# A change to a kernel

A Trainium2 kernel in raw Bass. Each change is traced through the code before it is run; then its result is given, and at the end why.

## The inputs

From the reference program:

~~~python
D_MODEL = 1024
BATCH = 1
SEQ = 512
DEPTH = 1
HEAD_DIM = 64
MIX_WIDTH = D_MODEL
NSA_WIDTH = MIX_WIDTH // 2
DSA_WIDTH = MIX_WIDTH - NSA_WIDTH
NSA_HEADS = NSA_WIDTH // HEAD_DIM
NSA_KV_HEADS = 2
NSA_KV_W = NSA_KV_HEADS * HEAD_DIM
DSA_HEADS = DSA_WIDTH // HEAD_DIM
DSA_KV_HEADS = 2
DSA_KV_W = DSA_KV_HEADS * HEAD_DIM
IDX_HEADS = 4
IDX_DIM = 64
CMP_BLOCK = 32
CMP_STRIDE = 16
CMP_HIDDEN = 256
SEL_BLOCK = 64
SEL_TOPN = 16
WINDOW = 512
DSA_TOPK_MAX = 256
ROPE_THETA = 10000.0
EPS = 1e-6
Q_BLOCK = 128
SEL_Q_BLOCK = 64
NEG = -1e30
FORCE = 1e6
ATTN_SCALE = HEAD_DIM ** -0.5
IN_WIDTHS = (NSA_WIDTH, NSA_KV_W, NSA_KV_W, NSA_KV_W, NSA_KV_W, NSA_KV_W, NSA_KV_W,
             3 * NSA_HEADS, NSA_WIDTH,
             DSA_WIDTH, DSA_KV_W, DSA_KV_W, IDX_HEADS * IDX_DIM, IDX_DIM, IDX_HEADS, DSA_WIDTH)
IN_COLS = sum(IN_WIDTHS)
DEPTH_2 = 2
CTX_LEN = 256
GRID_W = 64
N_MOD = 9
GROUP_W = 256
MIX_W = 4 * GROUP_W
FNET_HEADS = 4
FNET_HD = GROUP_W // FNET_HEADS
def setup_inputs(seed=0):
    out = dict(first_inputs(seed))
    for name, value in second_inputs(seed + 1).items():
        if name != "x":
            out[name + "_2"] = value
    return out
def setup_inputs(seed=0):
    import zlib
    import numpy as np
    out = dict(_drawn_inputs(seed))
    spreads = {}
    factors = {'norm_gain': 8.0,
     'nsa_q_gain': 8.0,
     'nsa_kc_gain': 30.849,
     'nsa_ks_gain': 8.0,
     'nsa_kw_gain': 8.0,
     'cmp_pe_k': 8.0,
     'cmp_k_b1': 29.246,
     'cmp_pe_v': 11.666,
     'cmp_v_b1': 64.0,
     'dsa_q_gain': 8.0,
     'dsa_k_gain': 8.0,
     'ctx_2': 200.0,
     'c_ctx_2': 66.968,
     'g_q_2': 200.0,
     'w_uq_2': 23.048,
     'g_kv_2': 200.0,
     'g_sgu_2': 200.0,
     'b_sgu_2': 200.0,
     's_pool_2': 175.488,
     'g_ffn2_2': 115.296,
     'b_ada_2': 5.333,
     'g_ffn1_2': 8.0,
     'w13_ffn1_2': 5.049,
     'w2_ffn1_2': 5.227,
     'g_mix_2': 19.602,
     'w_fnet_2': 64.0,
     'w_sgu_2': 3.789,
     'w_pool_2': 3.756,
     'w_ukv_2': 8.0}
    for name, (base, spread) in spreads.items():
        noise = np.random.default_rng([zlib.crc32(name.encode()), seed]).standard_normal(out[name].shape)
        drawn = base * np.exp(spread * noise) if base else spread * noise
        out[name] = jnp.asarray(drawn.astype(out[name].dtype))
    for name, factor in factors.items():
        out[name] = (out[name] * factor).astype(out[name].dtype)
    return out
~~~

## The kernel

This version passes the check below. Parts that the changes do not touch are left out, as marked.

~~~python
from contextlib import ExitStack, contextmanager
from itertools import count
import concourse.bass as bass
from concourse import mybir
P = 128
SERIAL = count()
F32 = mybir.dt.float32
F32R = mybir.dt.float32r
ALU = mybir.AluOpType
ACT = mybir.ActivationFunctionType
AX_X = mybir.AxisListType.X
D = 1024
KT = D // P
SEQ = 512
QT = SEQ // P
# ... lines 16 to 58 left out
TOK = SEQ + CTX
# ... lines 60 to 64 left out
GW = 256
MH = 4
QK_NOPE, QK_ROPE, V_HD = 64, 32, 64
QKW = QK_NOPE + QK_ROPE
Q_RANK, KV_RANK = 192, 128
# ... lines 70 to 76 left out
SPANS = [(0, SEQ), (SEQ, TOK)]
RING_W = 2048
class Tally:
    def __init__(self, sem, n=0):
        self.sem, self.n = sem, n
class Chain:
    def __init__(self, tally):
        self.t = tally
        self.eng = None
    def on(self, eng):
        self.eng = eng
        return self
    def mark(self, ins):
        ins.then_inc(self.t.sem, 1)
        self.t.n += 1
        return self.t.n
    def wait(self, n):
        self.eng.wait_ge(self.t.sem, n)
    def link(self, ins):
        self.wait(self.mark(ins))
class Core:
    def __init__(self, nc, ctx):
        self.nc, self.ctx = nc, ctx
        self.sems = {}
    def sb(self, name, shape, dt=F32):
        return self.ctx.enter_context(self.nc.sbuf_tensor(name, shape, dt))
    def tally(self, name):
        if name not in self.sems:
            self.sems[name] = Tally(self.ctx.enter_context(self.nc.semaphore(name)))
        return self.sems[name]
    def keep_warm(self, n, bank):
        for _ in range(n):
            self.nc.tensor.matmul(self.PS[:, bank, 0:P], self.ident[:], self.ident[:], start=True, stop=True)
@contextmanager
def scope(nc):
    with ExitStack() as st:
        yield lambda name, shape, dt=F32: st.enter_context(nc.sbuf_tensor(f"{name}_{next(SERIAL)}", shape, dt))
class Ring:
    def __init__(self, c, sb=None):
# ... lines 116 to 123 left out
        self.rounded = c.tally("w_rounded").sem
# ... lines 125 to 128 left out
        self.ahead = False
# ... lines 130 to 146 left out
        at = slice(m * RING_W // 2, (m + 1) * RING_W // 2)
# ... lines 148 to 189 left out
    c.PS = c.ctx.enter_context(nc.psum_tensor("PS", [P, 8, 512], F32))
    c.dve = Chain(c.tally("dve_step"))
    c.act = Chain(c.tally("act_step"))
    c.step = 0
# ... lines 194 to 196 left out
        def _(sp):
            sp.dma_start(c.ident[:], dram["identity"]).then_inc(const_in.sem, 16)
            sp.wait_ge(const_in.sem, 16)
        @block.vector
        def _(dve):
            nc.vector.memset(c.ones[:], 1.0 / D).then_inc(c.tally("w_split").sem, 2)
            nc.vector.memset(c.ones1[:], 1.0).then_inc(c.tally("w_used").sem, 2)
            nc.vector.memset(c.eps[:], EPS).then_inc(c.tally("psum_drained").sem, 2)
class Operand:
    def __init__(self, c, sb, n, tag, made=False):
        self.c, self.n = c, n
        self.hi, self.lo = sb(f"x_hi_{tag}", [P, KT, n], F32R), sb(f"x_lo_{tag}", [P, KT, n], F32R)
        self.ready = c.tally("x_ready")
        self.r0 = self.ready.n
        self.made = made
# ... lines 212 to 214 left out
        first, self.made = not self.made, True
        return first
    def wait(self, pe, k):
        pe.wait_ge(self.ready.sem, self.r0 + k + 1)
# ... lines 219 to 228 left out
        self.spans, self.gains, self.shifts = spans, gains, shifts
        self.sq, self.normed = normed, normed
# ... lines 231 to 279 left out
    def __init__(self, c, room, n_tok=TOK):
        self.nc, self.hT = c.nc, c.hT[:, :, 0:n_tok]
        self.total, self.sq = room[:, 0, 0:n_tok], room[:, 1:3, 0:n_tok]
        self.squared, self.added = c.tally("n_squared"), c.tally("n_added")
        self.b = {t: t.n for t in (self.squared, self.added)}
        self.squared.n += KT
        self.added.n += KT - 1
# ... lines 287 to 298 left out
    def __init__(self, c, sb, total, inv, banks, n_tok=TOK):
# ... lines 300 to 302 left out
        flat = c.PS[:].rearrange("p b n -> p (b n)")
        self.wide = flat[:, banks[2] * 512:banks[2] * 512 + n_tok]
        self.summed, self.rooted, self.spread, self.kept = (c.tally(n) for n in ("n_summed", "n_rooted", "v_spread", "v_kept"))
# ... lines 306 to 310 left out
        c, b, bank = self.c, self.b, self.banks
# ... lines 312 to 321 left out
    def scalar(self, act, meanwhile):
        c, b = self.c, self.b
        c.nc.scalar.activation(self.warm[:], c.eps[:], ACT.Sqrt)
        act.wait_ge(self.summed.sem, b[self.summed] + 1)
        c.nc.scalar.activation(self.roots[:], c.PS[:, self.banks[0], 0:2 * self.tt:2], ACT.Sqrt, bias=c.eps[:]).then_inc(self.rooted.sem, 1)
        meanwhile()
# ... lines 328 to 341 left out
    def __init__(self, c, sb, x, n, tag):
        super().__init__(c, sb, n, tag)
        self.x = x
        self.rounded = c.tally("x_rounded")
        self.b0 = self.rounded.n
        self.rounded.n += KT
    def wait_hi(self, pe, k):
        pe.wait_ge(self.rounded.sem, self.b0 + k + 1)
    def scalar(self, act, meanwhile):
        for k in range(KT):
            self.c.nc.scalar.activation(self.hi[:, k], self.x[:, k], ACT.Copy).then_inc(self.rounded.sem, 1)
            if k == 1:
                meanwhile()
# ... lines 355 to 361 left out
def opening(x, pe, products_of, finish, parts=(None,)):
# ... lines 363 to 398 left out
def project_rows(c, ring, x, w, col0, n_cols, tiles, out, after=None, beside=None, share=None):
    nc = c.nc
    hi, lo = x.hi, x.lo
# ... lines 402 to 406 left out
    for t0 in range(0, len(tiles), 4):
# ... lines 408 to 508 left out
    ring.ahead = after is not None
# ... lines 510 to 524 left out
    gain_in, squared, rooted, scaled, turned, rounded, split = (
        c.tally("lf_" + n).sem for n in ("gain_in", "squared", "rooted", "scaled", "turned", "rounded", "split"))
    with scope(nc) as sb:
        room = c.hT.rearrange("p k n -> p (k n)")
        rows, gain, sq = room[:, 0:QT * D].rearrange("p (t n) -> p t n", t=QT), room[:, QT * D:QT * D + D], room[:, QT * D + D:QT * D + 2 * D]
        ss, inv = sb("x_ss", [P, QT]), sb("x_inv", [P, QT])
        with nc.Block() as block:
            @block.sync
            def _(sp):
                for t in range(QT):
                    sp.dma_start(rows[:, t, :], dram["x"][t * P:(t + 1) * P, :]).then_inc(loaded[t], 16)
                    if t == 0:
                        sp.dma_start(gain, dram["norm_gain"]).then_inc(gain_in, 16)
                ring.load_ahead(sp, c.step, after)
# ... lines 539 to 588 left out
    ring.ahead = True
class TopK:
    ROUNDS = [(t, r) for t in range(1, QT) for r in range(TOPK // 8)]
    def __init__(self, c, scores, at, top):
        self.c, self.scores, self.at, self.top = c, scores, at, top
        self.done = 0
# ... lines 595 to 604 left out
def project_first(c, sb, ring, x, T, Q, KK, KL, Vx, rows, w1k, pe_t, tri, wi, topk, dram, share):
    nc = c.nc
    hi, lo = x.hi, x.lo
# ... lines 608 to 613 left out
    normed = [n for n in rotated if COL_TILES[n][0] in GAINED]
    tab_in, squared, summed, rooted, inverted, spread = (c.tally("fp_" + n).sem for n in ("tab_in", "squared", "summed", "rooted", "inverted", "spread"))
# ... lines 616 to 619 left out
    turned, stacked, split_done, key_ones = (c.tally("fp_" + n).sem for n in ("turned", "stacked", "split_done", "key_ones"))
    room = c.hT.rearrange("p k n -> p (k n)")
    X = room[:, 0:3 * SEQ].rearrange("p (q n) -> p q n", q=3)
    XS, A, sq = (room[:, i * SEQ:(i + 2) * SEQ].rearrange("p (q n) -> p q n", q=2) for i in (3, 5, 7))
    scored, relu, added, weighted = (c.tally("ix_" + n).sem for n in ("scored", "relu", "added", "weighted"))
    items = [(t, h) for t in range(1, QT) for h in range(IDX_HEADS)]
    R = [rows[:, m % 4, ROFF["z_n"] + SEQ // 2:ROFF["z_n"] + SEQ] if m < 4 else rows[:, m % 4, ROFF["z_d"]:ROFF["z_d"] + SEQ]
         for m in range(len(items))]
    cos, sin = sb("rot_cos", [P, SEQ]), sb("rot_sin", [P, SEQ])
# ... lines 629 to 910 left out
    ring.ahead = False
def compress(c, rows, T, KKc, KLc, Vc, topk, pe_t, tabs, w1k, gates, dram, share):
    nc = c.nc
# ... lines 914 to 920 stand in the diff
    with scope(nc) as sb:
        w1v = sb("cmp_w1", [P, NJ, CMP_HIDDEN])
# ... lines 923 to 926 left out
        cos, sin = sb("cmp_cos", [CMP_PAD, HD]), sb("cmp_sin", [CMP_PAD, HD])
        room = c.hT.rearrange("p k n -> p (k n)")
        S = room[:, 0:4 * SEQ].rearrange("p (i g n) -> p i g n", i=2, g=GROUPS)
        G = room[:, 4 * SEQ:8 * SEQ].rearrange("p (i j g c) -> p i j g c", i=2, j=NJ, g=GROUPS)
# ... lines 931 to 934 left out
        kraw, sq, A, B = (sb("cmp_" + x, [CMP_PAD, GROUPS, HD]) for x in ("kraw", "sq", "a", "b"))
        ss, rt, inv = (sb("cmp_" + x, [CMP_PAD, GROUPS]) for x in ("ss", "rt", "inv"))
        with nc.Block() as block:
            @block.sync
            def _(sp):
                for i, x in enumerate("kv"):
                    sp.dma_start(b1[:, i], dram[f"cmp_{x}_b1"]).then_inc(small_in, 16)
# ... lines 942 to 1029 left out
            def _(pool):
                nc.gpsimd.memset(G[:, :, :, :, N_CMP:CMP_PAD], 0.0).then_inc(zeroed, 1)
                pool.wait_ge(zeroed, 1)
                nc.gpsimd.memset(KLc[HD:HD + 4].bitcast(F32), 1.0).then_inc(zeroed, 1)
                pool.wait_ge(zeroed, 2)
                nc.gpsimd.memset(Vc[:], 1.0).then_inc(zeroed, 1)
            @block.vector
            def _(dve):
# ... lines 1038 to 1066 left out
                for a in range(2):
                    lo, hi = a * 32, a * 32 + 32
# ... lines 1069 to 1073 left out
                last.then_inc(normed, 1)
# ... lines 1075 to 1078 left out
                dve.wait_ge(kmoved, 1)
                ch.link(nc.vector.tensor_tensor(KLc[0:HD].rearrange("p g c -> p (g c)"), c.PS[0:HD, 4, 0:GROUPS * CMP_PAD],
                                                KKc[0:HD].rearrange("p g c -> p (g c)").bitcast(F32), ALU.subtract))
# ... lines 1082 to 1087 stand in the diff
        self.tiles = 1 if branch == "cmp" else t + 1
        self.keys = CMP_PAD if branch == "cmp" else (t + 1) * P
        self.head0 = HEAD_AT["q_d"] if branch == "dsa" else HEAD_AT["q_n"]
# ... lines 1091 to 1094 left out
def attend_first(c, sb, rows, O, Q, KK, KL, KKc, KLc, Vx, Vc, topk, tri, tabs, gates, dram, share):
    nc = c.nc
    order = [(t, b) for t in (3, 2, 0, 1) for b in (("cmp", "sel", "win", "dsa") if t == 0 else ("cmp", "sel", "win"))]
    units = [FirstUnit(t, b) for t, b in order + [(t, "dsa") for t in range(1, QT)]]
    n_units = len(units)
    rounds_at = [2, 4, 5, 1, 5, 5, 0, 0, 0, 0, 0, 1]
# ... lines 1101 to 1108 stand in the diff
    Mx = sb("row_max", [P, 3, GROUPS, 68])
    E = sb("exp_t", [P, 3, 512])
    OT = sb("o_turned", [66, GROUPS, 512])
# ... lines 1112 to 1114 left out
    chosen_mask = sb("chosen", [P, 9 * P], F32R)
    co, tmp = sb("co", [P, 2, HEADS]), sb("o_tmp", [P, 2, HEADS, HD])
# ... lines 1117 to 1120 left out
    items = [(i, g, kt) for i, u in enumerate(units) for g in range(GROUPS) for kt in range(u.tiles)]
    def wait_bank(pe, n):
        if n >= 2:
            pe.wait_ge(maxed, n - 1)
# ... lines 1125 to 1129 left out
    with nc.Block() as block:
        @block.sync
        def _(sp):
            ring = Ring(c)
            ring.load_ahead(sp, c.step, cols_step(ring, dram["w_out"], ALL_TILES))
            for i in range(n_units):
                share.load(sp, i)
        @block.tensor
        def _(pe):
# ... lines 1139 to 1168 left out
            def score(n):
                i, g, kt = items[n]
# ... lines 1171 to 1174 left out
                k_hi, k_lo = (KKc[:, g, keys], KLc[0:68, g, keys]) if u.branch == "cmp" else (KK[:, u.kv + g, keys], KL[0:68, u.kv + g, keys])
# ... lines 1176 to 1325 left out
        def _(dve):
# ... lines 1327 to 1351 left out
            def finish(i):
# ... lines 1353 to 1378 left out
            for i in range(n_units):
                k = units[i + 3].row_items if i + 3 < n_units else 0
                ahead = 2 * k // (first[i + 1] - first[i])
# ... lines 1382 to 1392 left out
                    maxes(i + 3, left, after)
                else:
                    for m in mine:
# ... lines 1396 to 1408 stand in the diff
    b = {t: t.n for t in (scored, masked, expd, turned, weighed, drained)}
# ... lines 1410 to 1417 stand in the diff
    first = [0]
    for u in units:
# ... lines 1420 to 1422 left out
    def s_ps(i, lo, hi):
        return c.PS[:].rearrange("p b n -> p (b n)")[:, s_banks[i % 2] * 512 + lo:s_banks[i % 2] * 512 + hi]
# ... lines 1425 to 1430 stand in the diff
        @block.tensor
        def _(pe):
            def score(i):
                u = units[i]
                if i >= 2:
# ... lines 1436 to 1442 stand in the diff
                pe.wait_ge(expd.sem, b[expd] + i + 1)
                if p >= NPT:
                    pe.wait_ge(moved[(p - NPT) % 2].sem, bm[(p - NPT) % 2] + (p - NPT) // 2 + 1)
# ... lines 1446 to 1448 left out
                last.then_inc(turned.sem, 1)
            def weigh(p):
                i, a, n = pieces[p]
                u = units[i]
                pe.wait_ge(moved[p % 2].sem, bm[p % 2] + p // 2 + 1)
                n_out = len(out_banks)
                if u.group >= n_out and (i == 0 or units[i - 1].group != u.group) and a == 0:
                    pe.wait_ge(drained.sem, b[drained] + u.group - n_out + 1)
                bank = out_banks[u.group % n_out]
# ... lines 1458 to 1461 left out
                last.then_inc(weighed.sem, 1)
# ... lines 1463 to 1547 left out
def project_cols(c, ring, x, w, tiles, spans, drain, after=None, wide=None, refill=None, share=None, warm=0, sums=None):
    nc = c.nc
    hi, lo = x.hi, x.lo
# ... lines 1551 to 1567 left out
    def squares(act, i):
        for d in (2 * i, 2 * i + 1):
            if d == len(tiles) - 2:
                act.wait_ge(half.sem, half0 + 2)
            else:
                act.wait_ge(ring.drained, s0 + i + 3)
            sums.square(act, d)
# ... lines 1575 to 1709 left out
    ring.ahead = after is not None
    ring.due = ring.ahead and sums is not None
def turn_rows(c, tiles, n_tok_tiles, out, ring=None, refill=None, share=None):
    nc = c.nc
    turned, rounded, split = c.tally("tr_turned"), c.tally("tr_rounded"), c.tally("tr_split")
    b = {t: t.n for t in (turned, rounded, split)}
    items = [(j, a, min(a + 4, n_tok_tiles)) for j in range(len(tiles)) for a in range(0, n_tok_tiles, 4)]
    with nc.Block() as block:
        @block.sync
        def _(sp):
            if refill:
                for i in range(2):
                    refill.load(sp, i)
            if share:
                share.load_conditions(sp)
                share.load(sp, 0)
# ... lines 1726 to 1775 left out
        self.at = 0
# ... lines 1777 to 1781 left out
    def __init__(self, ada, s, bufs, product, shares, finish, earlier=None):
# ... lines 1783 to 1819 left out
    def finish(self, dve, ch, some=None):
        ada, nc = self.ada, self.ada.nc
        which = some or self.finish_list
# ... lines 1823 to 1827 left out
        at = lambda l, v, m: ada.c.mod[:, l, v, m * KT:(m + 1) * KT]
# ... lines 1829 to 1838 left out
def first_block(c, dram):
    nc = c.nc
    O = c.hT.rearrange("p k n -> p (k n)")[:, 0:QT * D].rearrange("p (t n) -> p t n", t=QT)
    with scope(nc) as sb1:
        rows = sb1("first_rows", [P, QT, ROW_COLS])
# ... lines 1844 to 1849 left out
        room = c.hT.rearrange("p k n -> p (k n)")[:, 9 * SEQ:]
        tri, wi = room[:, 9 * P:10 * P], room[:, 10 * P:10 * P + QT * IDX_HEADS].rearrange("p (t h) -> p t h", t=QT)
        at = 10 * P + QT * IDX_HEADS
        topk = TopK(c, room[:, 0:9 * P], {1: 0, 2: 2 * P, 3: 5 * P}, room[:, at:at + 8])
        pe_t = room[:, at + 8:at + 8 + CMP_BLOCK].rearrange("p (i j) -> p i j", i=2)
        Q, KK, KL = sb1("Q", [P, N_ROT, SEQ], F32R), sb1("KK", [P, N_KEYS, SEQ], F32R), sb1("KL", [P, N_KEYS, SEQ], F32R)
# ... lines 1856 to 1874 left out
    def __init__(self, c, sb, dram):
        self.c = c
        self.rows = sb("refill", [P, 2, TT, 2 * P])
        self.src = [dram["x"].rearrange("(t p) n -> p t n", p=P), dram["ctx"].rearrange("(t p) n -> p t n", p=P)]
        self.loaded = [c.tally(f"rf_loaded{i}").sem for i in range(2)]
        self.turned, self.moved = c.tally("rf_turned").sem, c.tally("rf_moved").sem
# ... lines 1881 to 1909 left out
    def wait(self, dve, i):
        dve.wait_ge(self.moved, 3 * i + 3)
# ... lines 1912 to 1916 left out
        hi, lo = x.hi, x.lo
        refill = Refill(c, sb, dram)
        s_c, room = sb("ada_s", [P, 2, D]), sb("ada_room", [P, 3, D])
        share = AdaShare(c.ada, s_c, [room[:, i] for i in range(2)], room[:, 2], [1, 1, 1, 0], [(0, 0), (0, 1), (0, 2)])
        room = sb("first_squares", [P, 3, TOK])
# ... lines 1922 to 1941 left out
        self.items = []
# ... lines 1943 to 1946 left out
        self.at = {}
# ... lines 1948 to 1952 left out
        self.before = {}
# ... lines 1954 to 1968 left out
def ffn_seven(c, sb, ring, total, sums, w13, w2, gains, shifts, gates, spans, tag, after, spots, finish):
# ... lines 1970 to 1973 left out
    items, at = o.items, o.at
# ... lines 1975 to 1980 left out
        room = plain("plain_" + tag, [P, 2 * t_size + hid_size])
# ... lines 1982 to 1984 left out
    share = None
    if spots:
        product = sb("ada_product", [P, D])
        share = AdaShare(c.ada, sb("ada_s", [P, 2, D]), [sb("ada_w", [P, D])[:]], product[:], [1] * len(spots), finish)
# ... lines 1989 to 2002 left out
    flat = c.PS[:].rearrange("p b n -> p (b n)")
# ... lines 2004 to 2007 left out
    q_sum, q_hi, q_ready, q_used = c.tally("v_q_sum"), c.tally("v_q_hi"), c.tally("v_q_ready"), c.tally("v_q_used")
    snapped, posted, made = c.tally("v_snapped"), c.tally("v_posted"), c.tally("f_made")
# ... lines 2010 to 2020 left out
        bank = (2 + 2 * d) % 8 ^ (4 * turn)
# ... lines 2022 to 2059 left out
    with nc.Block() as block:
# ... lines 2061 to 2314 left out
        def _(dve):
# ... lines 2316 to 2385 left out
            def combine(j):
# ... lines 2387 to 2390 left out
                first = ch.mark(nc.vector.tensor_tensor(tt[:, 0], b12, b11, ALU.subtract))
# ... lines 2392 to 2485 left out
    ring.ahead = ring.due = after is not None
# ... lines 2487 to 2489 left out
class Loads:
    def __init__(self, c, name, pairs):
        self.t, self.pairs = c.tally(name), pairs
        self.t.n += 16 * len(pairs)
        self.n = self.t.n
    def issue(self, sp):
        for dst, src in self.pairs:
            sp.dma_start(dst, src).then_inc(self.t.sem, 16)
    def wait(self, eng):
        eng.wait_ge(self.t.sem, self.n)
# ... lines 2500 to 2503 left out
def mix_layer(c, ring, l, total, sums, dram, after, shares, finish, early):
# ... lines 2505 to 2507 left out
    n_out = spans[-1][1]
    n_tt = n_out // P
    mod = lambda v, m: c.mod[:, l, v, m * KT:(m + 1) * KT]
    with scope(nc) as sbm:
# ... lines 2512 to 2520 stand in the diff
            latent = Latent(c, l, sbo("latent_w", [P, Latent.SIZE]) if last else flat[:, 4 * TOK:4 * TOK + Latent.SIZE], dram)
            dft_head = sbo("dft_head", [P, 2 * P])
            head_in = Loads(c, "ft_head_in", [(dft_head[:], dram["dft_head"])])
            with scope(nc) as sbx:
                sq = mixf.rearrange("p k n -> p (k n)")[:, 0:4 * TOK].rearrange("p (k n) -> p k n", k=4)
# ... lines 2526 to 2547 left out
                project_cols(c, ring, x, w, kv + REST_TILES, SPANS, drain_in, rows_step(ring, w, OFF_G, 2 * GW),
                             len(kv) if last else None, share=share)
                project_rows(c, ring, x, w, OFF_G, 2 * GW, list(range(n_tt)), rows, cols_step(ring, dram["w_out_2"][l], ALL_TILES),
                             RankNorms(c, sbx, x, cqT, ckvT, spans, dram["g_q"][l], dram["g_kv"][l], [latent.loads, head_in]), share=rest)
# ... lines 2552 to 2559 stand in the diff
                mixing_tail(c, ring, ft, pl, gt, att, *back)
        x = Split(c, sbm, mixf, n_out, f"mix{l}")
# ... lines 2562 to 2569 left out
class Latent:
    SIZE = 4 * MH * QKW + 2 * MH * 64 + 2 * SEQ
    def __init__(self, c, l, room, dram):
# ... lines 2573 to 2581 left out
class RankNorms:
    def __init__(self, c, sb, x, cqT, ckvT, spans, g_q, g_kv, ahead):
# ... lines 2584 to 2593 left out
    def squares(self, act):
        for rows, y, spans, rank, gain, sq, inv, banks in self.jobs:
            n = spans[-1][1]
            self.c.nc.scalar.activation(sq[:, :, 0:n], y[:, :, 0:n], ACT.Square).then_inc(self.squared.sem, 1)
    def roots(self, act):
        act.wait_ge(self.summed.sem, self.b[self.summed] + 2)
        for rows, y, spans, rank, gain, sq, inv, banks in self.jobs:
# ... lines 2601 to 2603 left out
            last.then_inc(self.rooted.sem, 1)
    def tensor(self, pe, i):
        if i > 0:
            return
        for m, (rows, y, spans, rank, gain, sq, inv, banks) in enumerate(self.jobs):
            pe.wait_ge(self.squared.sem, self.b[self.squared] + m + 1)
# ... lines 2610 to 2613 left out
            last.then_inc(self.summed.sem, 1)
    def vector(self, dve, ch, i, n_steps):
        for m, (rows, y, spans, rank, gain, sq, inv, banks) in enumerate(self.jobs):
# ... lines 2617 to 2619 left out
            self.loads.wait(dve)
            dve.wait_ge(self.rooted.sem, self.b[self.rooted] + m + 1)
            ch.link(self.c.nc.vector.reciprocal(inv[:, 0:n], inv[:, 0:n]))
            for j in range(y.shape[1]):
# ... lines 2624 to 2637 stand in the diff
                items.append(("q", h, n, a, e))
                if n == 0:
                    items.append(("qs", h, n, a, e))
            for n, (a, e) in enumerate(SPANS):
                items.append(("k", h, n, a, e))
        for t in range(TT):
# ... lines 2644 to 2715 stand in the diff
        def finish(ch, g, rs, drained):
            ch.link(nc.vector.reciprocal(co[:], rs[:, MH * g:MH * (g + 1)]))
# ... lines 2718 to 2729 stand in the diff
        self.items = [(j, a, min(a + 4, n_tt)) for j in range(2) for a in range(0, n_tt, 4)]
        self.turned, self.moved = c.tally("tr_turned"), c.tally("tr_split")
        self.b = {t: t.n for t in (self.turned, self.moved)}
        for t in self.b:
            t.n += len(self.items)
    def tensor(self, rows, bank):
        for n, (j, a, e) in enumerate(self.items):
# ... lines 2737 to 2739 left out
            last.then_inc(self.turned.sem, 1)
    def scalar(self, act, bank):
        for n, (j, a, e) in enumerate(self.items):
            act.wait_ge(self.turned.sem, self.b[self.turned] + n + 1)
            self.c.nc.scalar.activation(self.out(j)[:, a * P:e * P], self.c.PS[:, bank + n, 0:(e - a) * P], ACT.Copy
                                        ).then_inc(self.moved.sem, 1)
    def wait_moved(self, pe):
        pe.wait_ge(self.moved.sem, self.b[self.moved] + len(self.items))
class Fourier:
    def __init__(self, c, sb, l, spans, fT, mixf, dram, head, head_in, seq):
# ... lines 2750 to 2772 left out
    def sequence(self, pe, i):
# ... lines 2774 to 2776 left out
        step = SEQ // (e - a)
        k0, k1 = a // P, e // P
# ... lines 2779 to 2789 left out
    def scalar(self, act, i):
        j, n = self.seq_items[i]
        a, e = self.spans[n]
        act.wait_ge(self.seq.sem, self.b[self.seq] + i + 1)
        self.c.nc.scalar.activation(self.F[:, j, a:e], self.c.PS[:, 4 + i, 0:e - a], ACT.Copy, scale=((e - a) * 64) ** -0.5
                                    ).then_inc(self.out.sem, 1)
# ... lines 2796 to 2804 left out
class Pooling:
# ... lines 2806 to 2817 left out
    def vector_sums(self, dve, ch):
        nc = self.c.nc
        Z, R = self.Z, self.S[0]
# ... lines 2821 to 2853 left out
        def _(sp):
            pl.loads.issue(sp)
# ... lines 2856 to 2872 left out
        def _(act):
            att_back.scalar(act, 4)
            ft.scalar(act, 0)
            gated_back.scalar(act, 0)
            for i in range(1, n_seq):
                ft.scalar(act, i)
                if i == 1:
                    ring.round(act, c.step + 1, (c.step + 1) // 2, (c.step + 1) % 2, RING_W)
        @block.vector
        def _(dve):
            ft.vector_heads(dve)
            gt.vector_out(dve, gated)
            pl.vector_sums(dve, c.dve.on(dve))
            ring.rest(dve, c.step + 1, (c.step + 1) // 2, (c.step + 1) % 2, RING_W)
            ft.vector_out(dve)
            pl.vector_out(dve)
    ring.second = True
class Gating:
    def __init__(self, c, n_tt, rows, mixf):
        self.c, self.n_tt, self.rows, self.mixf = c, n_tt, rows, mixf
        names = ("gelu", "squared", "rooted", "mixed", "summed", "gated")
        self.gelu, self.squared, self.rooted, self.mixed, self.summed, self.gated = (c.tally("sg_" + x) for x in names)
        counts = ((self.gelu, 1), (self.squared, 1), (self.rooted, 1), (self.mixed, n_tt), (self.summed, 1), (self.gated, n_tt))
# ... lines 2896 to 2903 stand in the diff
        self.gain_in = Loads(self.c, "sg_gain_in", [(self.gain[:], g)])
# ... lines 2905 to 2922 stand in the diff
            return
        if t == 0:
            self.gain_in.wait(nc.vector)
# ... lines 2926 to 2930 left out
    def tensor(self, pe, ft):
        nc, c, b = self.c.nc, self.c, self.b
        self.loads.wait(pe)
# ... lines 2934 to 2953 left out
def finish_output(c, dram, out):
    nc = c.nc
    g_in, stored, turned, rooted, scaled = (c.tally("o_" + x).sem for x in ("gain_in", "stored", "turned", "rooted", "scaled"))
    items = [(t, half) for t in range(QT) for half in range(2)]
    with scope(nc) as sb:
        gain = sb("g_final", [P, D])
        sq = sb("o_sq", [P, D])
        ss, inv, warm = sb("o_ss", [P, QT]), sb("o_inv", [P, QT]), sb("o_warm", [P, 1])
# ... lines 2962 to 2964 left out
            def _(pe):
                for n, (t, half) in enumerate(items):
                    for j in range(4):
                        last = nc.tensor.transpose(c.PS[:, n, j * P:(j + 1) * P], c.hT[:, 4 * half + j, t * P:(t + 1) * P], c.ident[:])
                    last.then_inc(turned, 1)
            @block.scalar
            def _(act):
                ch = c.act.on(act)
                nc.scalar.activation(warm[:], c.eps[:], ACT.Sqrt)
                for t in range(QT):
                    act.wait_ge(turned, 2 * t + 2)
                    ch.link(nc.scalar.activation(sq[:], c.PS[:, 2 * t:2 * t + 2, :].rearrange("p b n -> p (b n)"), ACT.Square, accum_out=ss[:, t:t + 1]))
                    nc.scalar.activation(ss[:, t:t + 1], ss[:, t:t + 1], ACT.Sqrt, bias=c.eps[:], scale=1.0 / D).then_inc(rooted, 1)
# ... lines 2978 to 2989 left out
            def _(sp):
                sp.dma_start(gain[:], dram["g_final"]).then_inc(g_in, 16)
                for n, (t, half) in enumerate(items):
                    at = slice(half * 512, half * 512 + 512)
                    sp.wait_ge(scaled, n + 1)
                    sp.dma_start(out[t * P:(t + 1) * P, at], rows[:, t, at]).then_inc(stored, 16)
                sp.wait_ge(stored, 16 * len(items))
# ... lines 2997 to 3148 left out
~~~

## The check

Each version is built for the chip and then run in the instruction-level simulator with its race detector on. The run must end, and the outputs must be finite and agree with the reference within bounds. A version can fail by a data race, a semaphore race, a deadlock, NaN or inf, wrong values, a read of memory that it has not written, or a refusal by the build. The simulator fills memory that was never written with NaN and refuses most reads of bytes that still belong to an earlier tile.

## Change 1, to the kernel above

~~~diff
--- before.py
+++ after.py
@@ -914,7 +914,9 @@
     w1_in, w2_in, small_in, tabs_in, kv_in = (c.tally("cmp_" + n).sem for n in ("w1_in", "w2_in", "small_in", "tabs_in", "wk_in"))
     zeroed, stacked, shifted, gathered = (c.tally("cmp_" + n).sem for n in ("zeroed", "stacked", "shifted", "gathered"))
     hid_done, silu_done, hid_turned, hid_moved, out_done = (c.tally("cmp_" + n).sem for n in ("hid", "silu", "hid_turned", "hid_moved", "out"))
-    squared, rooted, summed, normed, kturned, kmoved = (c.tally("cmp_" + n).sem for n in ("squared", "rooted", "summed", "normed", "kturned", "kmoved"))
+    norm_steps = [c.tally("rn_" + n) for n in ("squared", "rooted", "summed")]
+    squared, rooted, summed = (t.sem for t in norm_steps)
+    normed, kturned, kmoved = (c.tally("cmp_" + n).sem for n in ("normed", "kturned", "kmoved"))
     NJ = CMP_BLOCK // 2
     HT = CMP_HIDDEN // P
     GC = GROUPS * CMP_PAD
@@ -1082,6 +1084,8 @@
                 dve.wait_ge(out_done, 2)
                 ch.link(nc.vector.tensor_scalar(Vc[0:CMP_PAD, :, 0:HD], c.PS[0:CMP_PAD, 5, 0:GROUPS * HD].rearrange("p (g d) -> p g d", g=GROUPS),
                                                 valid[:], None, ALU.mult))
+    for t in norm_steps:
+        t.n += 1
 class FirstUnit:
     def __init__(self, t, branch):
         self.t, self.branch = t, branch
@@ -1101,8 +1105,10 @@
     sc_at = topk.at
     early = topk.done
     last_round = {t: TopK.ROUNDS.index((t, TOPK // 8 - 1)) for t in range(1, QT)}
-    names = ("rowed", "maxed", "turned", "moved", "copied", "spread", "scored", "expd", "weighed", "kept", "backed", "finished", "added", "rounded", "picked")
-    rowed, maxed, turned, moved, copied, spread, scored, expd, weighed, kept, backed, finished, added, rounded, picked = (
+    of_items = [c.tally("at_" + x) for x in ("scored", "expd", "weighed")]
+    scored, expd, weighed = (t.sem for t in of_items)
+    names = ("rowed", "maxed", "turned", "moved", "copied", "spread", "kept", "backed", "finished", "added", "rounded", "picked")
+    rowed, maxed, turned, moved, copied, spread, kept, backed, finished, added, rounded, picked = (
         c.tally("af_" + x).sem for x in names)
     QR = sb("qr", [P, 3, HEADS, P], F32R)
     Rv = sb("row_max_t", [P, 2, GROUPS, P])
@@ -1396,13 +1402,15 @@
                         select(m)
                 share.vector(dve, ch, i)
             finish(n_units - 1)
+    for t in of_items:
+        t.n += len(items)
 class Unit:
     def __init__(self, q, k, v, mask, group, at, scale, needs=0):
         self.q, self.k, self.v, self.mask, self.group, self.at, self.scale = q, k, v, mask, group, at, scale
         self.needs = needs
         self.keys = P * len(v)
         self.pieces = [(a, min(4, len(v) - a)) for a in range(0, len(v), 4)]
-def attend(c, sb, tag, units, s_banks, pt_banks, out_banks, finish, room, between=None, chosen=None, share=None):
+def attend(c, sb, tag, units, s_banks, pt_banks, out_banks, finish, room, between=None, chosen=None, share=None, ahead=None):
     nc = c.nc
     names = ["scored", "masked", "expd", "turned", "weighed", "drained"]
     scored, masked, expd, turned, weighed, drained = (c.tally("at_" + x) for x in names)
@@ -1410,8 +1418,9 @@
     moved = [c.tally("at_moved_even"), c.tally("at_moved_odd")]
     bm = [t.n for t in moved]
     most = max(u.keys for u in units)
-    S = sb("at_s_" + tag, [P, 2, most])
     NPT = len(pt_banks)
+    at_s = 3 * most + NPT * 512
+    S = room[:, at_s:at_s + 2 * most].rearrange("p (i n) -> p i n", i=2) if room.shape[1] >= at_s + 2 * most else sb("at_s_" + tag, [P, 2, most])
     E = room[:, 0:3 * most].rearrange("p (i n) -> p i n", i=3)
     PT = room[:, 3 * most:3 * most + NPT * 512].rearrange("p (i n) -> p i n", i=NPT)
     mx, rs = sb("at_mx_" + tag, [P, len(units)]), sb("at_rs_" + tag, [P, len(units)])
@@ -1425,6 +1434,8 @@
     with nc.Block() as block:
         @block.sync
         def _(sp):
+            if ahead:
+                ahead.issue(sp)
             if share:
                 for i in range(len(units)):
                     share.load(sp, i)
@@ -1436,7 +1447,8 @@
                     pe.wait_ge(masked.sem, b[masked] + i - 1)
                 for lo in range(0, u.keys, 512):
                     hi = min(u.keys, lo + 512)
-                    last = nc.tensor.matmul(s_ps(i, lo, hi), u.q, u.k(lo, hi), start=True, stop=True)
+                    for one, (q, k) in enumerate(((0, 0), (0, 1), (1, 0))):
+                        last = nc.tensor.matmul(s_ps(i, lo, hi), u.q[q], u.k[k][:, lo:hi], start=(one == 0), stop=(one == 2))
                 last.then_inc(scored.sem, 1)
             def turn(p):
                 i, a, n = pieces[p]
@@ -2512,9 +2524,9 @@
         mixf = sbm("mixf", [P, KT, n_out])
         with scope(nc) as sbo:
             fT = sbo("fT", [P, 2, n_out])
-            cqT = sbo("cqT", [96, 2, n_out])
-            ckvT = sbo("ckvT", [KV_RANK, 1, TOK])
-            krT = sbo("krT", [QKW, 2, TOK])
+            tables = sbo("latent_or_dft", [P, 2 * QT * SEQ])
+            cqT, ckvT, krT = (tables[0:n, at:at + k * m].rearrange("p (k n) -> p k n", k=k) for n, at, k, m in (
+                (96, 0, 2, n_out), (KV_RANK, 2 * n_out, 1, TOK), (QKW, 2 * n_out + TOK, 2, TOK)))
             Z = sbo("pool_z", [P, 2, ZL])
             rows = sbo("sgu_rows", [P, TT, 2 * GW])
             flat = mixf.rearrange("p k n -> p (k n)")
@@ -2552,8 +2564,8 @@
             gt = Gating(c, n_tt, rows, mixf)
             gt.mixing_room(sbo, dram["w_sgu_t"][l], dram["b_sgu_t"][l])
             att = sbo("att", [P, n_tt, MH * V_HD])
-            seq = FourierTables(c, sbo, l, dram)
-            attention_mixer(c, l, spans, cqT, ckvT, krT, att, dram, gt, latent, seq, flat)
+            seq = FourierTables(c, sbo, tables, l, dram)
+            attention_mixer(c, l, spans, cqT, ckvT, krT, att, dram, gt, latent, seq, flat, ring.plain[:, :, (c.step + 1) % 2])
             with scope(nc) as sb:
                 ft, pl = Fourier(c, sb, l, spans, fT, mixf, dram, dft_head, head_in, seq), Pooling(c, sb, l, spans, Z, mixf, dram)
                 back = [Turned(c, n_tt, lambda j: mixf[:, 2 + j], "att"), Turned(c, n_tt, lambda j: mixf[:, 4 + j], "sgu")]
@@ -2624,14 +2636,18 @@
                 last = ch.mark(self.c.nc.vector.scalar_tensor_tensor(y[:, j, 0:n], y[:, j, 0:n], gain[:, j:j + 1], inv[:, 0:n],
                                                                      ALU.mult, ALU.mult))
             ch.wait(last)
-def attention_mixer(c, l, spans, cqT, ckvT, krT, att, dram, gt, latent, seq, room):
+def attention_mixer(c, l, spans, cqT, ckvT, krT, att, dram, gt, latent, seq, room, idle):
     nc = c.nc
     n_out = spans[-1][1]
     with scope(nc) as sb:
-        qT, kT = sb("qT", [QKW, MH, n_out]), sb("kT", [QKW, MH, TOK])
+        q_hi, q_lo = sb("q_hi", [QKW, MH, n_out], F32R), sb("q_lo", [QKW, MH, n_out], F32R)
+        k_hi, k_lo = sb("k_hi", [QKW, MH, TOK], F32R), sb("k_lo", [QKW, MH, TOK], F32R)
         V = sb("v2", [P, TT, MH * V_HD])
         made, taken = c.tally("mla_made"), c.tally("mla_taken")
         m0, t0 = made.n, taken.n
+        q_made, q_rounded, q_rest, k_rounded, r_made, r_rounded = (c.tally("mla_" + x) for x in (
+            "q_made", "q_rounded", "q_rest", "k_rounded", "rope_made", "rope_rounded"))
+        b = {t: t.n for t in (q_made, q_rounded, q_rest, k_rounded, r_made, r_rounded)}
         items = []
         for h in range(MH):
             for n, (a, e) in enumerate(spans):
@@ -2644,72 +2660,115 @@
             items.append(("v", 0, t, t * P, (t + 1) * P))
         gt_at = len(items) // 2
         gt.norm_room(sb, dram["g_sgu_rows"][l])
-        with scope(nc) as tmp:
-            w_uq, w_uqs, w_ukv, cosT, sinT, loads = latent.w_uq, latent.w_uqs, latent.w_ukv, latent.cos, latent.sin, latent.loads
-            gt.square_room(tmp)
-            A, B = tmp("mla_a", [QKW, SEQ]), tmp("mla_b", [QKW, SEQ])
-            kr = room[0:QKW, 0:TOK]
-            with nc.Block() as block:
-                @block.sync
-                def _(sp):
-                    for ahead in (gt.gain_in, gt.loads, seq.loads):
-                        ahead.issue(sp)
-                @block.tensor
-                def _(pe):
-                    loads.wait(pe)
-                    for i, (what, h, n, a, e) in enumerate(items):
-                        if i >= 6:
-                            pe.wait_ge(taken.sem, t0 + i - 5)
-                        bank = c.PS[:, i % 6, :]
-                        if what in ("q", "qs"):
-                            wt = w_uq if what == "q" else w_uqs
-                            for j in range(2):
-                                last = nc.tensor.matmul(bank[0:QKW, 0:e - a], wt[:, j, h * QKW:(h + 1) * QKW], cqT[:, j, a:e],
-                                                        start=(j == 0), stop=(j == 1))
-                        elif what == "k":
-                            last = nc.tensor.matmul(bank[0:QK_NOPE, 0:e - a], w_ukv[:, h, 0, :], ckvT[:, 0, a:e], start=True, stop=True)
-                        else:
-                            last = nc.tensor.matmul(bank[:, 0:MH * V_HD], ckvT[:, 0, a:e], w_ukv[:, :, 1, :], start=True, stop=True)
-                        last.then_inc(made.sem, 1)
-                    c.keep_warm(5, 6)
-                @block.scalar
-                def _(act):
-                    gt.scalar(act)
-                @block.vector
-                def _(dve):
-                    ch = c.dve.on(dve)
-                    rope = slice(QK_NOPE, QKW)
-                    loads.wait(dve)
-                    ch.mark(nc.vector.tensor_tensor(A[rope], krT[rope, 0, 0:SEQ], cosT[rope], ALU.mult))
-                    ch.mark(nc.vector.tensor_copy(kr[rope, SEQ:TOK], krT[rope, 0, SEQ:TOK]))
-                    ch.link(nc.vector.tensor_tensor(B[rope], krT[rope, 1, 0:SEQ], sinT[rope], ALU.mult))
-                    ch.link(nc.vector.tensor_tensor(kr[rope, 0:SEQ], A[rope], B[rope], ALU.add))
-                    for i, (what, h, n, a, e) in enumerate(items):
-                        bank = c.PS[:, i % 6, :]
-                        dve.wait_ge(made.sem, m0 + i + 1)
-                        if what == "q" and n == 0:
-                            nc.vector.tensor_tensor(A[:], bank[0:QKW, 0:SEQ], cosT[:], ALU.mult).then_inc(taken.sem, 1)
-                            dve.wait_ge(taken.sem, t0 + i + 1)
-                        elif what == "qs":
-                            nc.vector.tensor_tensor(B[:], bank[0:QKW, 0:SEQ], sinT[:], ALU.mult).then_inc(taken.sem, 1)
-                            dve.wait_ge(taken.sem, t0 + i + 1)
-                            ch.link(nc.vector.tensor_tensor(qT[:, h, 0:SEQ], A[:], B[:], ALU.add))
-                        elif what == "q":
-                            nc.vector.tensor_copy(qT[:, h, a:e], bank[0:QKW, 0:e - a]).then_inc(taken.sem, 1)
-                        elif what == "k":
-                            nc.vector.tensor_copy(kT[0:QK_NOPE, h, a:e], bank[0:QK_NOPE, 0:e - a]).then_inc(taken.sem, 1)
-                            nc.vector.tensor_copy(kT[rope, h, a:e], kr[rope, a:e])
-                        else:
-                            nc.vector.tensor_copy(V[:, n, :], bank[:, 0:MH * V_HD]).then_inc(taken.sem, 1)
-                        if i == gt_at:
-                            gt.vector_sums(dve)
+        w_uq, w_uqs, w_ukv, cosT, sinT, loads = latent.w_uq, latent.w_uqs, latent.w_ukv, latent.cos, latent.sin, latent.loads
+        at_sq = TOK + n_out // P * GW
+        gt.square_room(room[:, TOK:at_sq])
+        A, B = (idle[0:QKW, 0, i * SEQ:(i + 1) * SEQ] for i in range(2))
+        qf = idle[0:QKW, 1, 0:2 * n_out].rearrange("p (i n) -> p i n", i=2)
+        rope = slice(QK_NOPE, QKW)
+        kr = room[0:QKW, 0:TOK]
+        with nc.Block() as block:
+            @block.sync
+            def _(sp):
+                for ahead in (gt.gain_in, gt.loads):
+                    ahead.issue(sp)
+            @block.tensor
+            def _(pe):
+                loads.wait(pe)
+                for i, (what, h, n, a, e) in enumerate(items):
+                    if i >= 6:
+                        pe.wait_ge(taken.sem, t0 + i - 5)
+                    bank = c.PS[:, i % 6, :]
+                    if what in ("q", "qs"):
+                        wt = w_uq if what == "q" else w_uqs
+                        for j in range(2):
+                            last = nc.tensor.matmul(bank[0:QKW, 0:e - a], wt[:, j, h * QKW:(h + 1) * QKW], cqT[:, j, a:e],
+                                                    start=(j == 0), stop=(j == 1))
+                    elif what == "k":
+                        last = nc.tensor.matmul(bank[0:QK_NOPE, 0:e - a], w_ukv[:, h, 0, :], ckvT[:, 0, a:e], start=True, stop=True)
+                    else:
+                        last = nc.tensor.matmul(bank[:, 0:MH * V_HD], ckvT[:, 0, a:e], w_ukv[:, :, 1, :], start=True, stop=True)
+                    last.then_inc(made.sem, 1)
+                c.keep_warm(5, 6)
+            @block.scalar
+            def _(act):
+                def round_k(h):
+                    for i, (what, at, n, a, e) in enumerate(items):
+                        if what == "k" and at == h:
+                            act.wait_ge(made.sem, m0 + i + 1)
+                            nc.scalar.activation(k_hi[0:QK_NOPE, h, a:e], c.PS[0:QK_NOPE, i % 6, 0:e - a], ACT.Copy
+                                                 ).then_inc(k_rounded.sem, 1)
+                def round_q(h):
+                    act.wait_ge(q_made.sem, b[q_made] + h + 1)
+                    if len(spans) > 1:
+                        act.wait_ge(taken.sem, t0 + max(i for i, x in enumerate(items) if x[0:2] == ("q", h)) + 1)
+                    nc.scalar.activation(q_hi[:, h, :], qf[:, h % 2, :], ACT.Copy).then_inc(q_rounded.sem, 1)
+                round_k(0)
+                round_q(0)
+                gt.gelus(act)
+                round_k(1)
+                round_q(1)
+                gt.squares(act)
+                round_k(2)
+                act.wait_ge(r_made.sem, b[r_made] + 1)
+                nc.scalar.activation(k_hi[rope], kr[rope, None, :].to_broadcast([QK_ROPE, MH, TOK]), ACT.Copy).then_inc(r_rounded.sem, 1)
+                round_q(2)
+                round_k(3)
+                round_q(3)
+                gt.root(act)
+            @block.gpsimd
+            def _(pool):
+                for h in range(MH):
+                    pool.wait_ge(q_rounded.sem, b[q_rounded] + h + 1)
+                    nc.gpsimd.tensor_tensor(q_lo[:, h, :], qf[:, h % 2, :], q_hi[:, h, :].bitcast(F32), ALU.subtract).then_inc(q_rest.sem, 1)
+                    if h == 1:
+                        pool.wait_ge(r_rounded.sem, b[r_rounded] + 1)
+                        nc.gpsimd.tensor_tensor(k_lo[rope], kr[rope, None, :].to_broadcast([QK_ROPE, MH, TOK]), k_hi[rope].bitcast(F32),
+                                                ALU.subtract)
+            @block.vector
+            def _(dve):
+                ch = c.dve.on(dve)
+                loads.wait(dve)
+                ch.mark(nc.vector.tensor_tensor(A[rope], krT[rope, 0, 0:SEQ], cosT[rope], ALU.mult))
+                ch.mark(nc.vector.tensor_copy(kr[rope, SEQ:TOK], krT[rope, 0, SEQ:TOK]))
+                ch.link(nc.vector.tensor_tensor(B[rope], krT[rope, 1, 0:SEQ], sinT[rope], ALU.mult))
+                nc.vector.tensor_tensor(kr[rope, 0:SEQ], A[rope], B[rope], ALU.add).then_inc(r_made.sem, 1)
+                k_done = 0
+                for i, (what, h, n, a, e) in enumerate(items):
+                    bank = c.PS[:, i % 6, :]
+                    dve.wait_ge(made.sem, m0 + i + 1)
+                    if what == "q" and n == 0:
+                        if h > 0:
+                            dve.wait_ge(q_made.sem, b[q_made] + h)
+                        nc.vector.tensor_tensor(A[:], bank[0:QKW, 0:SEQ], cosT[:], ALU.mult).then_inc(taken.sem, 1)
+                        dve.wait_ge(taken.sem, t0 + i + 1)
+                    elif what == "qs":
+                        nc.vector.tensor_tensor(B[:], bank[0:QKW, 0:SEQ], sinT[:], ALU.mult).then_inc(taken.sem, 1)
+                        dve.wait_ge(taken.sem, t0 + i + 1)
+                        if h >= 2:
+                            dve.wait_ge(q_rest.sem, b[q_rest] + h - 1)
+                        nc.vector.tensor_tensor(qf[:, h % 2, 0:SEQ], A[:], B[:], ALU.add).then_inc(q_made.sem, 1)
+                    elif what == "q":
+                        nc.vector.tensor_copy(qf[:, h % 2, a:e], bank[0:QKW, 0:e - a]).then_inc(taken.sem, 1)
+                    elif what == "k":
+                        k_done += 1
+                        dve.wait_ge(k_rounded.sem, b[k_rounded] + k_done)
+                        nc.vector.tensor_tensor(k_lo[0:QK_NOPE, h, a:e], bank[0:QK_NOPE, 0:e - a], k_hi[0:QK_NOPE, h, a:e].bitcast(F32),
+                                                ALU.subtract).then_inc(taken.sem, 1)
+                    else:
+                        nc.vector.tensor_copy(V[:, n, :], bank[:, 0:MH * V_HD]).then_inc(taken.sem, 1)
+                    if i == gt_at:
+                        gt.vector_sums(dve)
         made.n += len(items)
         taken.n += len(items)
+        for t, d in ((q_made, MH), (q_rounded, MH), (q_rest, MH), (k_rounded, MH * len(SPANS)), (r_made, 1), (r_rounded, 1)):
+            t.n += d
         units, groups = [], []
         for t in range(n_out // P):
             kt = list(range(TT)) if t < QT else list(range(QT, TT))
             for h in range(MH):
-                units.append(Unit(qT[:, h, t * P:(t + 1) * P], lambda lo, hi, h=h, k0=kt[0] * P: kT[:, h, k0 + lo:k0 + hi],
+                q, k0 = slice(t * P, (t + 1) * P), kt[0] * P
+                units.append(Unit((q_hi[:, h, q], q_lo[:, h, q]), (k_hi[:, h, k0:], k_lo[:, h, k0:]),
                                   [V[:, x, h * V_HD:min(h + 2, MH) * V_HD] for x in kt], None, len(groups), h * V_HD, QKW ** -0.5))
             groups.append(t)
         co = sb("mla_co", [P, MH])
@@ -2718,12 +2777,12 @@
             nc.vector.tensor_tensor(att[:, g, :].rearrange("p (h d) -> p h d", h=MH),
                                     c.PS[:, 7, 0:MH * V_HD].rearrange("p (h d) -> p h d", h=MH),
                                     co[:, :, None].to_broadcast([P, MH, V_HD]), ALU.mult).then_inc(drained.sem, 1)
-        attend(c, sb, f"m{l}", units, [0, 2], [4, 5, 6], [7], finish, room, gt.between)
+        attend(c, sb, f"m{l}", units, [0, 2], [4, 5, 6], [7], finish, room, gt.between, ahead=seq.loads)
 class FourierTables:
-    def __init__(self, c, sb, l, dram):
-        self.CL, self.SL = sb("dft_cos", [P, QT, SEQ]), sb("dft_nsin", [P, QT, SEQ])
+    def __init__(self, c, sb, room, l, dram):
+        self.CL, self.SL = (room[:, i * QT * SEQ:(i + 1) * QT * SEQ].rearrange("p (t n) -> p t n", t=QT) for i in range(2))
         self.wf = sb("w_fnet", [P, 2, P])
-        self.loads = Loads(c, "ft_seq_in", [(self.CL[:], dram["dft_cos"]), (self.SL[:], dram["dft_nsin"]), (self.wf[:], dram["w_fnet"][l])])
+        self.loads = Loads(c, "ft_seq_in", [(self.CL, dram["dft_cos"]), (self.SL, dram["dft_nsin"]), (self.wf[:], dram["w_fnet"][l])])
 class Turned:
     def __init__(self, c, n_tt, out, tag):
         self.c, self.out, self.tag = c, out, tag
@@ -2896,8 +2955,8 @@
         self.b = {t: t.n for t, _ in counts}
         for t, d in counts:
             t.n += d
-    def square_room(self, sb):
-        self.sq = sb("sgu_sq", [P, self.n_tt, GW])
+    def square_room(self, room):
+        self.sq = room.rearrange("p (t n) -> p t n", t=self.n_tt)
     def norm_room(self, sb, g):
         self.gain = sb("sgu_gain", [P, MH, 64])
         self.ss = sb("sgu_ss", [P, self.n_tt * MH])
@@ -2905,18 +2964,20 @@
     def mixing_room(self, sb, w_t, b_t):
         self.wsT, self.bs = sb("w_sgu", [P, MH, P]), sb("b_sgu", [P, MH])
         self.loads = Loads(self.c, "sg_in", [(self.wsT[:], w_t), (self.bs[:], b_t)])
-    def scalar(self, act):
+    def gelus(self, act):
+        G = self.rows[:, 0:self.n_tt]
+        self.c.nc.scalar.activation(G, G, ACT.Gelu_apprx_tanh).then_inc(self.gelu.sem, 1)
+    def squares(self, act):
+        act.wait_ge(self.gelu.sem, self.b[self.gelu] + 1)
+        self.c.nc.scalar.activation(self.sq, self.rows[:, 0:self.n_tt, GW:2 * GW], ACT.Square).then_inc(self.squared.sem, 1)
+    def root(self, act):
         nc, b = self.c.nc, self.b
-        G = self.rows[:, 0:self.n_tt]
-        nc.scalar.activation(G, G, ACT.Gelu_apprx_tanh).then_inc(self.gelu.sem, 1)
-        act.wait_ge(self.gelu.sem, b[self.gelu] + 1)
-        nc.scalar.activation(self.sq[:], G[:, :, GW:2 * GW], ACT.Square).then_inc(self.squared.sem, 1)
         act.wait_ge(self.summed.sem, b[self.summed] + 1)
         nc.scalar.activation(self.ss[:], self.ss[:], ACT.Sqrt, bias=self.c.eps[:], scale=1.0 / 64).then_inc(self.rooted.sem, 1)
     def vector_sums(self, dve):
         nc, b = self.c.nc, self.b
         dve.wait_ge(self.squared.sem, b[self.squared] + 1)
-        nc.vector.reduce_sum(self.ss[:], self.sq[:].rearrange("p t (h d) -> p (t h) d", h=MH), AX_X).then_inc(self.summed.sem, 1)
+        nc.vector.reduce_sum(self.ss[:], self.sq.rearrange("p t (h d) -> p (t h) d", h=MH), AX_X).then_inc(self.summed.sem, 1)
     def between(self, ch, t):
         nc = self.c.nc
         if t >= self.n_tt:
~~~

### Trace

1. The hunks in order.
 - `compress`: `squared, rooted, summed` now come from tallies `rn_*`, and each `n` gains 1 at the end.
 - `attend_first`: `scored, expd, weighed` become `at_*`, and each `n` gains `len(items)`.
 - `attend`: new `ahead` argument; `S` moves into `room`; the sync queue issues `ahead`; scores become three matmuls per chunk.
 - `mix_layer`: `cqT`, `ckvT`, `krT` become slices of `tables`, which the DFT tables also use; the mixer receives `ring.plain[:, :, (c.step + 1) % 2]`.
 - `attention_mixer`: high and low F32R parts of q and k, six new tallies, ACT and Pool work, scratch in `idle` and `room`.
 - `FourierTables` takes `room`. `Gating.scalar` is split in three, and `sq` becomes a room slice.

2. Shared semaphores. `compress` waits on raw counts from 0, so it must be the first user of the `rn_` names. `RankNorms` reads `self.b[...]`, a base taken at construction, inside `mix_layer`. The `+= 1` matches if each semaphore rises once in `compress`; those increments are left out. In `attend_first`, `score(n)` takes `items[n]`, one item per (unit, group, key tile), and `len(items)` is added; the increments are also left out. `attend` uses `b = {t: t.n ...}`. Six names are merged away if `rn_` is the `RankNorms` prefix, and six `mla_` names arrive, so the count stays level.

3. `S` in `room`. For layer 0 with `n_out` = 768, `room` is 8 × 768 = 6144 wide. `most` = 768 and `NPT` = 3, so `at_s` = 2304 + 1536 = 3840 and `S` ends at 5376. `E` holds 0–2304 and `PT` 2304–3840, so nothing overlaps. The latent weights at 3072–6144 lie under `PT` and `S`, but their readers sit in the previous Block. With `n_out` = 512 the room is 4096 wide, which is under 5376, so the `sb` branch is taken. The overlap question closes.

4. `tables` is 2 × 4 × 512 = 4096 wide. `cqT` takes 0–1536, `ckvT` 1536–2304, `krT` 2304–3840. Do the DFT loads overwrite a live `cqT`? `for ahead in (gt.gain_in, gt.loads)` no longer holds `seq.loads`; they go out in `attend`'s Block through `ahead.issue(sp)`, after the projection Block that reads `cqT` and `krT`. `self.loads` still counts three transfers, so the target is unchanged. Closed.

5. Room during projection: `kr` takes 0–768, `sq` 768–2304, and the latent weights start at 3072. In the last layer `sq` is 768–1792 of 4096. No overlap.

6. Layer 0 items are, per head, q, qs, q, k, k, then six v: 26 in all, with `gt_at` = 13. Could ACT and DVE lock up? ACT runs `round_k(0)`, which needs `made` of items 3 and 4; PE makes items 0–5 without waiting. DVE does items 0–2, then at item 3 waits for `k_rounded` 1, which ACT supplies before anything from DVE. `round_q(0)` needs `q_made` 1 (item 1) and `taken` 3 (item 2). For head 1, item 8 needs `k_rounded` 3; ACT reaches it after `gelus`, and PE's item 8 needs `taken` 3. No cycle.

7. Middle trip, head 2. Item 11 waits `q_rest` 1, Pool's head 0, which needs `q_rounded` 1. Item 13 needs `k_rounded` 5, after `gt.squares`. `vector_sums` then waits for `squared`, already issued. ACT next waits `r_made`, signalled before DVE's item loop. Pool's wait for `r_rounded` comes after its head 1, while item 16 needs only `q_rest` 2. Last: `root` waits for `summed` from item 13. With one span there are 22 items, `gt_at` = 11 is head 2's second k, and the same order holds. Deadlock closes.

8. Data hazards on `qf`. `qf[:, h % 2]` is rewritten at head 2 only after `q_rest` 1, and Pool's subtraction followed ACT's read. ACT's read of columns 512–768 waits for `taken` of the last q item. Each k bank is read by ACT, then by DVE after `k_rounded`, and PE reuses it after `taken`; ACT and DVE never share a live bank, and `keep_warm` uses bank 6.

9. `A` at head 0: does the first q product overwrite `A` while the `kr` sum still reads it? The sum lost its `ch.link` and carries only `r_made`; the `h > 0` wait skips head 0. Both instructions are on DVE, and the dependence is write after read. The Trainium skill's VectorE page says the next op does not start until the pipe empties; its warning concerns reads of fresh writes, which this is not. `B` is rewritten after a `taken` wait on `A`'s write. Here the order is the engine's own; whether the detector asks for more is not shown.

10. `k_lo[rope]` on Pool reads `kr` and `k_hi[rope]`, both at partition 64, after `r_rounded`. The copied `kr[rope, SEQ:TOK]` was completed by the `link` on `B` before the sum. All Pool operands are in SBUF, so the skill's PSUM rule for GpSimd is kept.

11. Score matmuls: `u.k[k][:, lo:hi]` cuts 512 and 256 columns from `k_hi[:, h, k0:]`. For tiles from `QT` on, `k0` = 512 leaves 256. The chunk starts at its first product and stops at its third; hi·hi, hi·lo and lo·hi cover the product apart from lo·lo. The rope rows and the first 64 rows of both parts are written before the Block ends.

12. `idle` is the other ring slot. `A` and `B` need 1024 columns and `qf` 1536. Its shape is left out; `mixing_tail` rounds step `c.step + 1` only later. Space during attention in layer 0: four parts of 12 KiB against two (+24), less `S` (6) and the merged tables (15), about +3 KiB per partition; the total cannot be formed.

13. The deadlock paths, `qf` reuse, room ranges and score arithmetic all hold. The riskiest new access is the write into the `idle` slot, which rests on unprinted ring code; next is `A` at head 0, closed by DVE's in-order start. No certain fault appears, so the forecast is a pass, with a race as the main remaining doubt.

Verdict before the run: it passes the check (chance of passing: 68 in 100).

### Result

The version failed with a data race.

~~~text
RaceCondition: Single-core race (core 0)
WRITE(w_plain_55) without proper synchronization with prior op READ(w_plain_55) which is DVE instruction #1282, but this WRITE is only synchronized with DVE instructions through #1281.
Prior Instruction I-12216 : DVE TensorTensor wait:S[dve_step]>=241 out=[dt.float32@mixf_79_set+393216:[[6144, 32], [1, 512]]] in=[dt.float32@w_plain_55_set+524288:[[8192, 32], [1, 512]], dt.float32@w_plain_55_set+524800:[[8192, 32], [1, 512]]] op=AluOpType.add  update:S[mla_rope_made]++1
Current Instruction I-12218 : DVE TensorTensor wait:S[mla_made]>=1 out=[dt.float32@w_plain_55_set:[[8192, 96], [1, 512]]] in=[dt.float32@PS_set:[[4096, 96], [1, 512]], dt.float32@mixf_79_set+5120:[[6144, 96], [1, 512]]] op=AluOpType.mult  update:S[mla_taken]++1
~~~

## Trying a fix

Step 9 named this pair but wrongly closed it by engine order. DVE #1282 (I-12216) is the sum into `kr[rope, 0:SEQ]`, reading `A[rope]` and `B[rope]`, both in `w_plain_55` through `idle`. I-12218 is the first q product, writing `A[:]` over the same columns. It waits only for `mla_made` 1, a TensorE increment, while the last wait on DVE's own work, `dve_step` 241, covers instructions through #1281. The change replaced the sum's `ch.link` by `then_inc(r_made.sem, 1)`, with no DVE wait, and `if h > 0` skips head 0. The repair has to make DVE wait for the sum before `A` is overwritten. One wait on `r_made` directly after the sum restores what the link did and keeps the signal for ACT. Later rewrites of `A`, `B` and `qf` already have waits.

~~~diff
--- before.py
+++ after.py
@@ -2734,4 +2734,5 @@
                 ch.link(nc.vector.tensor_tensor(B[rope], krT[rope, 1, 0:SEQ], sinT[rope], ALU.mult))
                 nc.vector.tensor_tensor(kr[rope, 0:SEQ], A[rope], B[rope], ALU.add).then_inc(r_made.sem, 1)
+                dve.wait_ge(r_made.sem, b[r_made] + 1)
                 k_done = 0
                 for i, (what, h, n, a, e) in enumerate(items):
~~~

The new wait names the sum's own increment, so every later DVE write to `A` or `B` follows its reads. It adds no increment and no space, and the sum precedes the wait on the same queue, so it cannot deadlock. In the second layer `b[r_made]` is 1, matching the addition at the end. The remaining doubt is a second fault hidden so far: another write into the `idle` slot, shared counts in left-out lines, or rounding differences. Chance of passing: 82 in 100.

The patched version failed with a data race.

~~~text
RaceCondition: Serialization hazard (Pool instruction with Q7 core 4 reading SBUF partitions 64-79 then Pool instruction with Q7 core 0 reading SBUF partitions 64-79): the earlier instruction is Pool instruction #102 and engine Pool is only synchronized with Pool instructions through #100 when the current instruction issues; two Q7 cores both reading, or both writing, the same 16 SBUF partitions at the same time can corrupt data and hang the Pool engine (seen on trn2 hardware). Make the Pool engine wait for the earlier instruction's completion before it issues the current one.
Earlier instruction:
I-12202 :  PL TensorTensor wait:S[mla_q_rounded]>=2 out=[dt.float32r@q_lo_100_set+768:[[3072, 96], [1, 768]]] in=[dt.float32@w_plain_55_set+4864:[[8192, 96], [1, 768]], dt.float32@q_hi_99_set+768:[[3072, 96], [1, 768]]] op=AluOpType.subtract  update:S[mla_q_rest]++1
Current instruction:
[cut]
~~~

### A second try, on top of the first

The first fault is gone; another that it hid now shows. The earlier instruction, Pool #102 (I-12202), is `q_lo[:, h, :]` for `h == 1`, over 96 partitions from 0, so core 4 serves 64-79. The message is cut before its current instruction; by the printed order that is `k_lo[rope]`, whose operands start at partition 64, so core 0 serves 64-79. Pool has waited only for `q_rounded` and `r_rounded`, both raised by ACT, and is synchronized through #100. The change added both subtractions with no Pool wait between them. The same slip follows: `q_lo` for head 2 comes after `k_lo[rope]`, which signals nothing. A repair needs a Pool wait on `q_rest` 2 before `k_lo[rope]`, and one on that instruction's completion after it. `r_rounded` can carry this, as only Pool waits on it.

~~~diff
--- before.py
+++ after.py
@@ -2724,6 +2724,8 @@
                     if h == 1:
                         pool.wait_ge(r_rounded.sem, b[r_rounded] + 1)
+                        pool.wait_ge(q_rest.sem, b[q_rest] + h + 1)
                         nc.gpsimd.tensor_tensor(k_lo[rope], kr[rope, None, :].to_broadcast([QK_ROPE, MH, TOK]), k_hi[rope].bitcast(F32),
-                                                ALU.subtract)
+                                                ALU.subtract).then_inc(r_rounded.sem, 1)
+                        pool.wait_ge(r_rounded.sem, b[r_rounded] + 2)
             @block.vector
             def _(dve):
@@ -2763,5 +2765,5 @@
         made.n += len(items)
         taken.n += len(items)
-        for t, d in ((q_made, MH), (q_rounded, MH), (q_rest, MH), (k_rounded, MH * len(SPANS)), (r_made, 1), (r_rounded, 1)):
+        for t, d in ((q_made, MH), (q_rounded, MH), (q_rest, MH), (k_rounded, MH * len(SPANS)), (r_made, 1), (r_rounded, 2)):
             t.n += d
         units, groups = [], []
~~~

Both boundaries between operands starting at 0 and at 64 now have a completion wait. Pool's increment of `r_rounded` is ordered after its wait for ACT's one, so the counts 1 and 2 are unambiguous, and the base rises by 2 for the next layer. No semaphore is added. Pool waits only for its own earlier work, so no cycle arises. The remaining risk is a later hidden fault, such as in `attend` or the shared tables. Chance of passing: 80 in 100.

The patched version passed the check.

The run confirms that the waits together remove both reported races, though no chip ran the patched version. The patch cures the Pool fault and meets the detector's rule for the Vector pair: head 0's product now waits for the `kr` sum, and Pool waits between operand starts 0 and 64. The second try's "no Pool wait between them" is too wide, since `pool.wait_ge(r_rounded.sem, b[r_rounded] + 1)` stood there; what was missing was a wait on Pool's own earlier subtraction. "Pool waits only for its own earlier work" fits the added waits alone, since `q_rounded` and the first `r_rounded` count come from ACT. No run tested the wait before head 2's subtraction alone.

## Why change 1 failed

The first message gives the rule: a DVE write after a DVE read of the same bytes also needs a completion wait or an explicit drain. `ch.link` supplied the wait before. Likely only the checker objects: by the VectorE page's model the product is held, its output starting in quadrant 0 after the sum's quadrant 2. No chip run shows it.

Pool counts Q7 cores from the operand's start partition, so different starts put two cores on the same partitions where the ranges overlap. That hazard is real on trn2. Before the change neither Pool subtraction existed.

The trace in hindsight. Step 9 went wrong. It found the exact pair, noting that the sum "lost its `ch.link`" and that "the `h > 0` wait skips head 0", then closed the question with engine order while conceding that the detector's demand was unknown.

It cited the VectorE page's "the next op does not start until the pipe empties" and left out a later sentence of the same paragraph, that a next op which is not held starts earlier. Whether this product is held was never worked out.

The printed code pointed to the missing wait. For later heads the same kind of pair, a sum reading `A` and then a product writing it, is guarded by `dve.wait_ge(q_made.sem, b[q_made] + h)`.

Step 10 missed the second fault. It noted that `kr` and `k_hi[rope]` are "both at partition 64", but did not compare that start with partition 0 of the neighbouring `q_lo` subtractions. `compress` already has a Pool wait between its memsets of `G` and `KLc[HD:HD + 4]`, which start at partitions 0 and 64.

Step 13 repeated the first error as "closed by DVE's in-order start" and ranked the `idle` slot above it. That write stays in the patched version, which passed the check. The counts of 26 and 22 items, the room ranges and the 3 KiB growth hold on recount.

To carry over. When a change replaces a completion wait on a Vector instruction with an increment that another engine awaits, check the next Vector instruction that overwrites its inputs: this race detector wants a wait or an explicit drain there even on one engine. For consecutive Pool compute instructions, compare the start partitions of the operands that both read, and of those that both write: where they differ and the ranges overlap, Pool needs a wait for the earlier one or an explicit drain.
